# A change to a kernel

A Trainium2 kernel in Tile. Each change is traced through the code before it is run; then its result is given, and at the end why.

## The inputs

From the reference program:

~~~python
D_MODEL = 1024
BATCH = 1
SEQ = 2048
DEPTH = 1
SSM_WIDTH = D_MODEL // 2
SSM_GROUP = 16
SSM_GROUPS = SSM_WIDTH // SSM_GROUP
SSM_STATE = 64
DT_MIN = 1e-3
DT_MAX = 1e-1
LAMBDA_RE_MAX = -1e-4
HGRN_WIDTH = D_MODEL // 2
HGRN_HEAD_DIM = 128
HGRN_HEADS = HGRN_WIDTH // HGRN_HEAD_DIM
HGRN_CHUNK = 64
NORM_EPS = 1e-6
IN_WIDTH = 2 * SSM_WIDTH + 5 * HGRN_WIDTH + 2 * D_MODEL
SPLIT_POINTS = (
    SSM_WIDTH,
    2 * SSM_WIDTH,
    2 * SSM_WIDTH + HGRN_WIDTH,
    2 * SSM_WIDTH + 2 * HGRN_WIDTH,
    2 * SSM_WIDTH + 3 * HGRN_WIDTH,
    2 * SSM_WIDTH + 4 * HGRN_WIDTH,
    2 * SSM_WIDTH + 5 * HGRN_WIDTH,
    2 * SSM_WIDTH + 5 * HGRN_WIDTH + D_MODEL,
)
kernel_name = 'hybrid_s5_hgrn2_gated_block'
~~~

The reference program's inputs, by name, type and shape:

~~~text
x: float32 [1, 2048, 1024]
norm_w: float32 [1, 1024]
w_in: float32 [1, 1024, 5632]
ssm_lambda_re: float32 [1, 32, 64]
ssm_lambda_im: float32 [1, 32, 64]
ssm_b_re: float32 [1, 32, 64, 16]
ssm_b_im: float32 [1, 32, 64, 16]
ssm_c_re: float32 [1, 32, 16, 64]
ssm_c_im: float32 [1, 32, 16, 64]
ssm_d: float32 [1, 32, 16]
ssm_log_dt: float32 [1, 32]
ssm_w_glu: float32 [1, 512, 512]
ssm_b_glu: float32 [1, 512]
hgrn_lb_logits: float32 [2, 512]
hgrn_norm_w: float32 [1, 512]
w_proj_a: float32 [1, 512, 1024]
w_proj_b: float32 [1, 512, 1024]
w_out: float32 [1, 1024, 1024]
final_norm_w: float32 [1024]
~~~

## The kernel

This version passes the check below. Parts that the changes do not touch are left out, as marked.

~~~python
import math
from contextlib import ExitStack
import numpy as np
import concourse.bass as bass
import concourse.tile as tile
from concourse import mybir
from concourse._compat import with_exitstack
from concourse.masks import make_identity
F32 = mybir.dt.float32
F32R = mybir.dt.float32r
I32 = mybir.dt.int32
U8 = mybir.dt.uint8
AF = mybir.ActivationFunctionType
ALU = mybir.AluOpType
PSUM = bass.MemoryType.PSUM
DRAM = bass.MemoryType.DRAM
L = 2048
D = 1024
HALF = 1024
NBLK = 2
G = 32
EPS = 1e-6
SL_U, SL_QF, SL_VO, SL_ZB, SL_ZA, SL_GA, SL_GB = 0, 2, 6, 10, 12, 14, 18
# ... lines 24 to 48 left out
):
    nc = tc.nc
    V = nc.vector
    S = nc.scalar
    P = nc.gpsimd
    mm = nc.tensor.matmul
    const = ctx.enter_context(tc.tile_pool(name="const", bufs=1))
    rp = ctx.enter_context(tc.tile_pool(name="rp", bufs=32))
    wpool = ctx.enter_context(tc.tile_pool(name="wpool", bufs=3))
    yp = ctx.enter_context(tc.tile_pool(name="yp", bufs=8))
    sp = ctx.enter_context(tc.tile_pool(name="sp", bufs=12))
    hp = ctx.enter_context(tc.tile_pool(name="hp", bufs=2))
    psd = ctx.enter_context(tc.tile_pool(name="psd", bufs=4, space=PSUM))
    psc = ctx.enter_context(tc.tile_pool(name="psc", bufs=2, space=PSUM))
    psm = ctx.enter_context(tc.tile_pool(name="psm", bufs=1, space=PSUM))
    pss = ctx.enter_context(tc.tile_pool(name="pss", bufs=1, space=PSUM))
    dram = ctx.enter_context(tc.tile_pool(name="dram", bufs=1, space=DRAM))
    w_d = dram.tile([128, G, 128], F32, name="w_d")
    v_d = dram.tile([128, G, 128], F32, name="v_d")
    m_d = dram.tile([128, G, 128], F32, name="m_d")
    e_d = dram.tile([128, G, 48], F32, name="e_d")
    u_d = [dram.tile([512, 8, 128], F32, name=f"u_d{a}") for a in range(2)]
    y_d = [[dram.tile([128, 4, 128], F32, name=f"y_d{a}_{b}") for b in range(8)] for a in range(2)]
    sg_d = [[dram.tile([128, HALF], F32, name=f"sg_d{a}_{j}") for j in range(16)] for a in range(2)]
    def s2(name):
        return sp.tile([128, 512], F32, name=name, tag="s")
    def y4(name):
        return yp.tile([128, 1024], F32, name=name, tag="y")
    def h2(name, tag):
        return hp.tile([128, 512], F32, name=name, tag=tag)
    def split(raw, hi, lo):
        S.activation(hi, raw, AF.Copy)
        V.tensor_tensor(lo, raw, hi.bitcast(F32), op=ALU.subtract)
    ident = const.tile([128, 128], F32, name="ident")
    make_identity(nc, ident)
    ones = const.tile([128, 128], F32, name="ones")
    P.memset(ones, 1.0)
    masks = const.tile([128, 6, 128], U8, name="masks")
    nw_t = const.tile([128, 8], F32, name="nw_t")
    bg_t = const.tile([128, 4], F32, name="bg_t")
    lb_t = const.tile([128, 2, 4], F32, name="lb_t")
    hnw_t = const.tile([128, 4], F32, name="hnw_t")
    d_t = const.tile([16, G], F32, name="d_t")
    r8 = const.tile([128, G], F32, name="r8")
    h0 = const.tile([128, G], F32, name="h0")
    lbp = const.tile([128, 2, 4], F32, name="lbp")
    carry = const.tile([128, 4, 128], F32, name="carry")
    s_buf = [const.tile([128, 4, 128], F32, name=f"s_buf{i}") for i in range(2)]
    small = const.tile([128, 256], F32, name="small")
    smi = const.tile([128, 64], I32, name="smi")
    nc.sync.dma_start(nw_t, nw)
    cnt = [0]
    def newton_rsqrt(ssq, n, inv_n, y):
        k = cnt[0] % 4
        cnt[0] += 1
        v = small[:, k * 32 : k * 32 + n]
        t = small[:, k * 32 + 16 : k * 32 + 16 + n]
        i = smi[:, k * 16 : k * 16 + n]
        V.tensor_scalar(v, ssq, inv_n, EPS, op0=ALU.mult, op1=ALU.add)
        V.tensor_scalar(i, v.bitcast(I32), 1, None, op0=ALU.logical_shift_right)
        V.tensor_scalar(y.bitcast(I32), i, -1.0, float(0x5F3759DF), op0=ALU.mult, op1=ALU.add)
        for _ in range(3):
            V.tensor_tensor(t, y, y, op=ALU.mult)
            V.scalar_tensor_tensor(t, t, -0.5, v, op0=ALU.mult, op1=ALU.mult)
            V.scalar_tensor_tensor(y, t, 1.5, y, op0=ALU.add, op1=ALU.mult)
    def exp32(x, e, t, ti):
        xc, k, r, p = t
        V.tensor_scalar(xc, x, -87.0, 88.0, op0=ALU.max, op1=ALU.min)
        V.tensor_scalar(k, xc, 1.0 / math.log(2.0), 12582912.0, op0=ALU.mult, op1=ALU.add)
        V.tensor_scalar(k, k, -12582912.0, None, op0=ALU.add)
        V.scalar_tensor_tensor(r, k, -0.693359375, xc, op0=ALU.mult, op1=ALU.add)
        V.scalar_tensor_tensor(r, k, 2.12194440e-4, r, op0=ALU.mult, op1=ALU.add)
        V.tensor_scalar(p, r, 1.0 / 40320, None, op0=ALU.mult)
        for c in (5040, 720, 120, 24, 6, 2, 1):
            V.scalar_tensor_tensor(p, p, 1.0 / c, r, op0=ALU.add, op1=ALU.mult)
        V.tensor_scalar(ti, k, 8388608.0, 127.0 * 8388608.0, op0=ALU.mult, op1=ALU.add)
        V.scalar_tensor_tensor(e, p, 1.0, ti.bitcast(F32), op0=ALU.add, op1=ALU.mult)
        V.scalar_tensor_tensor(e, x, -87.0, e, op0=ALU.is_ge, op1=ALU.mult)
    XH = [[[None] * NBLK for _ in range(8)] for _ in range(2)]
    XL = [[[None] * NBLK for _ in range(8)] for _ in range(2)]
    rst = const.tile([128, 16], F32, name="rst")
    ssx = const.tile([128, 16], F32, name="ssx")
    def norm_stats(a, b):
        t0 = a * HALF + b * 512
        c0 = a * 8 + b * 4
        for i in range(4):
            if a == 0:
                xr = y4(f"xr{a}{b}{i}")
            else:
                xr = wpool.tile([128, 1024], F32, name=f"xr{a}{b}{i}", tag="wr", bufs=2)
            nc.sync.dma_start(xr, xn[t0 + i * 128 : t0 + (i + 1) * 128, :])
            S.activation(xr, xr, AF.Square, accum_out=ssx[:, c0 + i : c0 + i + 1])
        newton_rsqrt(ssx[:, c0 : c0 + 4], 4, 1.0 / D, rst[:, c0 : c0 + 4])
        dg = s2(f"dg{a}{b}")
        for i in range(4):
            V.tensor_scalar(dg[:, i * 128 : (i + 1) * 128], ident, rst[:, c0 + i : c0 + i + 1], None, op0=ALU.mult)
        return dg
    def norm_apply(a, b, dg):
        t0 = a * HALF + b * 512
        ps = pss.tile([128, 512], F32, name=f"psn{a}{b}", tag="pss")
        mm(ps, ones, dg, start=True, stop=True)
        rb = s2(f"rb{a}{b}")
        S.activation(rb, ps, AF.Copy)
        for k in range(8):
            xr = s2(f"xtr{a}{b}{k}")
            nc.sync.dma_start(xr, xt[k, :, t0 : t0 + 512])
            V.scalar_tensor_tensor(xr, xr, nw_t[:, k : k + 1], rb, op0=ALU.mult, op1=ALU.mult)
            xh = rp.tile([128, 512], F32R, name=f"xh{a}{b}{k}", tag="r")
            xl = rp.tile([128, 512], F32R, name=f"xl{a}{b}{k}", tag="r")
            if a == 0 and b == 0 and k % 2 == 1:
                S.activation(xh, xr, AF.Copy)
                P.tensor_tensor(xl, xr, xh.bitcast(F32), op=ALU.subtract)
            else:
                split(xr, xh, xl)
            XH[a][k][b] = xh
            XL[a][k][b] = xl
    def load_w(src, shape, name):
        n = shape[1] * shape[2]
        raw = wpool.tile(shape, F32, name="r" + name, tag="wr", bufs=2)
        nc.sync.dma_start(raw, src)
        hi = wpool.tile(shape, F32R, name="h" + name, tag="wh")
        lo = wpool.tile(shape, F32R, name="l" + name, tag="wl")
        split(raw, hi, lo)
        return hi, lo
    def proj_feat(a, sl, evac, blks=(0, 1)):
        ps = {}
        for kh in range(2):
            hi, lo = load_w(wi[sl, kh], [128, 4, 256], f"w{a}_{sl}_{kh}{blks[0]}")
            for ft in range(2):
                for b in blks:
                    if kh == 0:
                        ps[ft, b] = psd.tile([128, 512], F32, name=f"pd{a}_{sl}_{ft}{b}", tag="psd")
                    o = ps[ft, b]
                    for k in range(4):
                        kk = kh * 4 + k
                        wh = hi[:, k, ft * 128 : (ft + 1) * 128]
                        wl = lo[:, k, ft * 128 : (ft + 1) * 128]
                        mm(o, wh, XH[a][kk][b], start=(kk == 0), stop=False)
                        mm(o, wh, XL[a][kk][b], start=False, stop=False)
                        mm(o, wl, XH[a][kk][b], start=False, stop=(kk == 7))
                    if kh == 1:
                        evac(ft, b, o)
                    yield
    def proj_tok(a, sl, evac):
        w = [load_w(wi[sl, kh], [128, 4, 256], f"w{a}_{sl}_{kh}") for kh in range(2)]
        for b in range(NBLK):
            ps = [None] * 4
            for kh in range(2):
                hi, lo = w[kh]
                for c in range(4):
                    if kh == 0:
                        ps[c] = psd.tile([128, 256], F32, name=f"pt{a}_{sl}_{b}{c}", tag="psd")
                    o = ps[c]
                    for k in range(4):
                        kk = kh * 4 + k
                        xh = XH[a][kk][b][:, c * 128 : (c + 1) * 128]
                        xl = XL[a][kk][b][:, c * 128 : (c + 1) * 128]
                        mm(o, xh, hi[:, k, :], start=(kk == 0), stop=False)
                        mm(o, xh, lo[:, k, :], start=False, stop=False)
                        mm(o, xl, hi[:, k, :], start=False, stop=(kk == 7))
                    if kh == 1:
                        evac(b, c, o)
                    if c % 2 == 1:
                        yield
    def proj_u(a):
        ut = {}
        for b in range(NBLK):
            for i in range(2):
                def evac(ft, b, ps, i=i):
                    f = i * 2 + ft
                    if b == 0:
                        ut[f] = yp.tile([128, 8, 128], F32, name=f"ut{a}{f}", tag="y")
                    S.activation(
                        ut[f][:, :, b * 64 : (b + 1) * 64], ps.rearrange("p (c s) -> p s c", s=8), AF.Copy
                    )
                    if b == 1:
                        nc.sync.dma_start(u_d[a][f * 128 : f * 128 + 128], ut[f])
                yield from proj_feat(a, SL_U + i, evac, (b,))
    def cmul_small(dst_re, dst_im, ar, ai, br, bi, t0, t1, eng):
        eng.tensor_tensor(t0, ar, br, op=ALU.mult)
        eng.tensor_tensor(t1, ai, bi, op=ALU.mult)
        eng.tensor_tensor(dst_re, t0, t1, op=ALU.subtract)
        eng.tensor_tensor(t0, ar, bi, op=ALU.mult)
        eng.tensor_tensor(t1, ai, br, op=ALU.mult)
        eng.tensor_tensor(dst_im, t0, t1, op=ALU.add)
    def small_params():
# ... lines 235 to 244 left out
        mx = small[:, 128:132]
        V.tensor_tensor(mx, lb_t[:, 0, :], lb_t[:, 1, :], op=ALU.max)
        df = small[:, 136:144].rearrange("p (a b) -> p a b", a=2)
        V.tensor_tensor(df, lb_t, mx.unsqueeze(1).to_broadcast([128, 2, 4]), op=ALU.subtract)
# ... lines 249 to 259 left out
    def ssm_build():
        A1 = sp.tile([128, 16, G], F32, name="A1", tag="s")
        A2 = sp.tile([128, 16, G], F32, name="A2", tag="s")
        col = [A1[:, i, :] for i in range(16)] + [A2[:, i, :] for i in range(16)]
        lr, li, dt, em, ar1, ai1, nr, cfr, cfi, den, q0, q1, q2, q3, e8 = col[:15]
        ti = smi[:, 16:48]
        for hh in range(2):
# ... lines 267 to 269 left out
        X1, X2, T1, T2 = [sp.tile([128, G, 16], F32, name=n, tag="s") for n in ("X1", "X2", "T1", "T2")]
# ... lines 271 to 275 left out
        P.tensor_scalar(T2, T2, -1.0, None, op0=ALU.mult)
        exp32(den, dt, (q0, q1, q2, q3), ti)
        V.tensor_scalar(lr, lr, -1e-4, None, op0=ALU.min)
        x = q0
        V.tensor_tensor(x, lr, dt, op=ALU.mult)
        V.tensor_scalar(x, x, -104.0, 1.0 / 256.0, op0=ALU.max, op1=ALU.mult)
        V.tensor_scalar(em, x, 1.0 / 40320, None, op0=ALU.mult)
        for c in (5040, 720, 120, 24, 6, 2, 1):
# ... lines 284 to 286 left out
        V.scalar_tensor_tensor(e8, em, 2.0, em, op0=ALU.add, op1=ALU.mult)
        for _ in range(2):
            V.scalar_tensor_tensor(e8, e8, 2.0, e8, op0=ALU.add, op1=ALU.mult)
        V.tensor_scalar(r8, e8, 1.0, None, op0=ALU.add)
        ya = y4("ang_a")
        yb = y4("ang_b")
        ang, kk, rr, qq = [ya[:, i * 256 : (i + 1) * 256] for i in range(4)]
        sn, cs, tt, cm = [yb[:, i * 256 : (i + 1) * 256] for i in range(4)]
        ang3 = ang.rearrange("p (j g) -> p j g", g=G)
# ... lines 296 to 306 left out
        V.tensor_scalar(rr, rr, 0.25, None, op0=ALU.mult)
        V.tensor_tensor(qq, rr, rr, op=ALU.mult)
# ... lines 309 to 311 left out
        V.scalar_tensor_tensor(sn, sn, 1.0, rr, op0=ALU.add, op1=ALU.mult)
# ... lines 313 to 315 left out
        V.tensor_scalar(cs, cs, 1.0, None, op0=ALU.add)
# ... lines 317 to 324 left out
        s0, k0 = sn3[:, 0, :], cs3[:, 0, :]
        V.tensor_scalar(q1, em, 1.0, None, op0=ALU.add)
        V.tensor_tensor(ar1, q1, k0, op=ALU.mult)
        V.tensor_tensor(ai1, q1, s0, op=ALU.mult)
        V.tensor_tensor(nr, em, k0, op=ALU.mult)
        V.tensor_tensor(nr, nr, cm0, op=ALU.add)
        V.tensor_tensor(q2, lr, lr, op=ALU.mult)
        V.tensor_tensor(q3, li, li, op=ALU.mult)
        V.tensor_tensor(den, q2, q3, op=ALU.add)
        V.reciprocal(den, den)
        V.tensor_tensor(q2, nr, lr, op=ALU.mult)
        V.tensor_tensor(q3, ai1, li, op=ALU.mult)
        V.tensor_tensor(q2, q2, q3, op=ALU.add)
        V.tensor_tensor(cfr, q2, den, op=ALU.mult)
        V.tensor_tensor(q2, ai1, lr, op=ALU.mult)
        V.tensor_tensor(q3, nr, li, op=ALU.mult)
        V.tensor_tensor(q2, q2, q3, op=ALU.subtract)
        V.tensor_tensor(cfi, q2, den, op=ALU.mult)
        AR = sp.tile([128, G, 16], F32, name="AR", tag="s")
        AI = sp.tile([128, G, 16], F32, name="AI", tag="s")
# ... lines 345 to 349 left out
        n = 1
        while n < 8:
            ta = tw[:, 0 : G * n].rearrange("p (g j) -> p g j", j=n)
            tb = tw[:, 512 : 512 + G * n].rearrange("p (g j) -> p g j", j=n)
# ... lines 354 to 364 left out
        EL = yp.tile([128, 2, G, 16], F32, name="EL", tag="y")
        EH = sp.tile([128, 2, G, 8], F32, name="EH", tag="s")
        for E, base, nn in ((EL, 1, 16), (EH, 5, 8)):
# ... lines 368 to 370 left out
            j = base
            while n < nn:
                ta = tw[:, 0 : G * n].rearrange("p (g j) -> p g j", j=n)
                tb = tw[:, 512 : 512 + G * n].rearrange("p (g j) -> p g j", j=n)
# ... lines 375 to 389 left out
        BB = sp.tile([128, G, 16], F32, name="BB", tag="s")
        BS = sp.tile([128, G, 16], F32, name="BS", tag="s")
        shp = [128, G, 16]
        crb = cfr.unsqueeze(2).to_broadcast(shp)
        cib = cfi.unsqueeze(2).to_broadcast(shp)
        t3 = tw[:, 0:512].rearrange("p (g j) -> p g j", j=16)
        P.tensor_tensor(BB, X1, crb, op=ALU.mult)
        P.tensor_tensor(t3, X2, cib, op=ALU.mult)
        P.tensor_tensor(BB, BB, t3, op=ALU.add)
        P.tensor_tensor(BS, X2, crb, op=ALU.mult)
        P.tensor_tensor(t3, X1, cib, op=ALU.mult)
        P.tensor_tensor(BS, BS, t3, op=ALU.subtract)
        yield
        zt = s2("zt")
        P.memset(zt, 0.0)
        for s in range(1, 8):
            for g0 in range(0, G, 8):
                nc.sync.dma_start(
                    m_d[s * 16 : s * 16 + 16, g0 : g0 + 8, 0 : 16 * s],
                    zt[0:16, 0:128].unsqueeze(1).to_broadcast([16, 8, 128])[:, :, 0 : 16 * s],
                )
        for q in range(4):
            gs = slice(q * 8, q * 8 + 8)
            W = yp.tile([128, 8, 8, 16], F32, name=f"W{q}", tag="y")
            C = yp.tile([128, 8, 8, 16], F32, name=f"C{q}", tag="y")
            Tm = yp.tile([128, 8, 8, 16], F32, name=f"Tm{q}", tag="y")
            sh4 = [128, 8, 8, 16]
            pw = lambda A, lo: A[:, gs, lo : lo + 8].unsqueeze(3).to_broadcast(sh4)
            bv = lambda B: B[:, gs, :].unsqueeze(2).to_broadcast(sh4)
            P.tensor_tensor(C, pw(AR, 0), bv(T1), op=ALU.mult)
            P.tensor_tensor(Tm, pw(AI, 0), bv(T2), op=ALU.mult)
            P.tensor_tensor(C, C, Tm, op=ALU.add)
            nc.sync.dma_start(v_d[:, gs, :], C.rearrange("p g t q -> p g (t q)"))
            Tw = yp.tile([128, 8, 8, 16], F32, name=f"Tw{q}", tag="y")
            V.tensor_tensor(W, pw(AR, 8), bv(BB), op=ALU.mult)
            V.tensor_tensor(Tw, pw(AI, 8), bv(BS), op=ALU.mult)
            V.tensor_tensor(W, W, Tw, op=ALU.add)
            KT = yp.tile([16, 8, 128], F32, name=f"KT{q}", tag="y")
            WT = yp.tile([128, 8, 128], F32, name=f"WT{q}", tag="y")
            yield
            for half in range(2):
                ps = pss.tile([128, 4, 128], F32, name=f"psw{q}{half}", tag="pss")
                for j in range(4):
                    g = half * 4 + j
                    nc.tensor.transpose(ps[:, j, :], W[:, g].rearrange("p s q -> p (s q)"), ident)
                S.activation(WT[:, half * 4 : half * 4 + 4, :], ps, AF.Copy)
                ps = pss.tile([16, 4, 128], F32, name=f"psk{q}{half}", tag="pss")
                for j in range(4):
                    g = half * 4 + j
                    mm(ps[:, j, 0:16], BB[:, q * 8 + g, :], T1[:, q * 8 + g, :], start=True, stop=True)
                    mm(ps[:, j, 16:128], BB[:, q * 8 + g, :], C[:, g, 0:7, :].rearrange("p t q -> p (t q)"),
                       start=True, stop=True)
                S.activation(KT[:, half * 4 : half * 4 + 4, :], ps, AF.Copy)
            nc.sync.dma_start(w_d[:, gs, :], WT)
            dd = sp.tile([16, 8, 16], F32, name=f"dd{q}", tag="s")
            sh = [16, 8, 16]
            P.tensor_tensor(dd, ident[0:16, 0:16].unsqueeze(1).to_broadcast(sh),
                            d_t[:, gs].unsqueeze(2).to_broadcast(sh), op=ALU.mult)
            P.tensor_tensor(KT[:, :, 0:16], KT[:, :, 0:16], dd, op=ALU.add)
            for s in range(8):
                nc.sync.dma_start(m_d[s * 16 : s * 16 + 16, gs, 16 * s : 128], KT[:, :, 0 : 128 - 16 * s])
    def ssm_tabs(a, b):
        gs = slice(b * 4, b * 4 + 4)
        E = sp.tile([128, 4, 48], F32, name=f"E{a}{b}", tag="s")
        nc.sync.dma_start(E, e_d[:, gs, :])
        CC = sp.tile([128, 4, 8, 16], F32, name=f"CC{a}{b}", tag="s")
        SS = sp.tile([128, 4, 8, 16], F32, name=f"SS{a}{b}", tag="s")
        T = sp.tile([128, 4, 8, 16], F32, name=f"T{a}{b}", tag="s")
        sh = [128, 4, 8, 16]
        lr_ = E[:, :, 0:16].unsqueeze(2).to_broadcast(sh)
        li_ = E[:, :, 16:32].unsqueeze(2).to_broadcast(sh)
        hr_ = E[:, :, 32:40].unsqueeze(3).to_broadcast(sh)
        hi_ = E[:, :, 40:48].unsqueeze(3).to_broadcast(sh)
        P.tensor_tensor(CC, lr_, hr_, op=ALU.mult)
        P.tensor_tensor(T, li_, hi_, op=ALU.mult)
        P.tensor_tensor(CC, CC, T, op=ALU.subtract)
        V.tensor_tensor(SS, lr_, hi_, op=ALU.mult)
        T_ = sp.tile([128, 4, 8, 16], F32, name=f"T_{a}{b}", tag="s")
        V.tensor_tensor(T_, li_, hr_, op=ALU.mult)
        V.tensor_tensor(SS, SS, T_, op=ALU.add)
        U = yp.tile([128, 2, 4, 128], F32, name=f"UW{a}{b}", tag="y")
        VM = yp.tile([128, 2, 4, 128], F32, name=f"VM{a}{b}", tag="y")
        src = u_d[a][b * 64 : b * 64 + 64].rearrange("(g p) s c -> s p g c", p=16)
        for s in range(8):
            nc.sync.dma_start(U[s * 16 : s * 16 + 16, 0], src[s])
        nc.sync.dma_start(U[:, 1], w_d[:, gs, :])
        nc.sync.dma_start(VM[:, 0], v_d[:, gs, :])
        nc.sync.dma_start(VM[:, 1], m_d[:, gs, :])
        return CC, SS, T, T_, U[:, 0], U[:, 1], VM[:, 0], VM[:, 1]
    def ssm_batch(a, b, tabs):
        gs = slice(b * 4, b * 4 + 4)
        CC, SS, T, T_, U, Wt, Vt, Mt = tabs
        C2 = CC.rearrange("p g a b -> p g (a b)")
        S2 = SS.rearrange("p g a b -> p g (a b)")
        ps = pss.tile([128, 4, 128], F32, name=f"psg{a}{b}", tag="pss")
        for j in range(4):
            mm(ps[:, j, :], Wt[:, j, :], U[:, j, :], start=True, stop=True)
        t1 = T.rearrange("p g a b -> p g (a b)")
        t2 = T_.rearrange("p g a b -> p g (a b)")
        V.tensor_tensor(t1, ps, C2, op=ALU.mult)
        V.tensor_tensor(t2[0:64], ps[64:128], S2[64:128], op=ALU.mult)
        V.tensor_tensor(t2[64:128], ps[0:64], S2[0:64], op=ALU.mult)
        V.tensor_tensor(t1, t1, t2, op=ALU.add)
        if a == 0:
            p0 = None
        else:
            p0 = small[:, 192 + (b % 2) * 16 : 196 + (b % 2) * 16]
            p1 = small[:, 200 + (b % 2) * 16 : 204 + (b % 2) * 16]
            hv = h0[:, gs]
            V.tensor_tensor(p0, hv, C2[:, :, 1], op=ALU.mult)
            V.tensor_tensor(p1[0:64], hv[64:128], S2[64:128, :, 1], op=ALU.mult)
            V.tensor_tensor(p1[64:128], hv[0:64], S2[0:64, :, 1], op=ALU.mult)
            V.tensor_tensor(p0, p0, p1, op=ALU.subtract)
        for j in range(4):
            g = b * 4 + j
            V.tensor_tensor_scan(
                t2[:, j, :], r8[:, g : g + 1].to_broadcast([128, 128]), t1[:, j, :],
                0.0 if a == 0 else p0[:, j : j + 1], op0=ALU.mult, op1=ALU.add,
            )
        V.tensor_tensor(t1, t2, C2, op=ALU.mult)
        t3 = sp.tile([128, 4, 128], F32, name=f"t3{a}{b}", tag="s")
        V.tensor_tensor(t3[0:64], t2[64:128], S2[64:128], op=ALU.mult)
        V.tensor_tensor(t3[64:128], t2[0:64], S2[0:64], op=ALU.mult)
        Hs = t2
        if a == 0:
            P.memset(Hs[:, :, 0:1], 0.0)
        else:
            P.tensor_copy(Hs[:, :, 0], hv)
        V.tensor_tensor(Hs[:, :, 1:128], t1[:, :, 0:127], t3[:, :, 0:127], op=ALU.subtract)
        if a == 0:
            V.tensor_tensor(h0[:, gs], t1[:, :, 127], t3[:, :, 127], op=ALU.subtract)
        yield
        py = pss.tile([128, 4, 128], F32, name=f"psy{a}{b}", tag="pss")
        for j in range(4):
            mm(py[:, j, :], Mt[:, j, :], U[:, j, :], start=True, stop=False)
            mm(py[:, j, :], Vt[:, j, :], Hs[:, j, :], start=False, stop=True)
        Yt = t1
        S.activation(Yt, py, AF.Copy)
        nc.sync.dma_start(y_d[a][b], Yt)
        yield
    def ssm(a, q0, q1):
        tabs = ssm_tabs(a, q0)
        prev = None
        for q in range(q0, q1):
            g = ssm_batch(a, q, tabs)
            next(g)
            yield
            if prev is not None:
                next(prev)
                yield
            if q + 1 < q1:
                tabs = ssm_tabs(a, q + 1)
            prev = g
        yield
        next(prev)
        yield
    YA = [[None] * 4 for _ in range(2)]
    YB = [[None] * 4 for _ in range(2)]
    def zb_pair(a, i):
        def evac(ft, b, ps):
            h = i * 2 + ft
            if b == 0:
                YB[a][h] = y4(f"yb{a}{h}")
            y = YB[a][h][:, b * 512 : (b + 1) * 512]
            S.activation(y, ps, AF.Sigmoid)
            V.scalar_tensor_tensor(y, ps, hnw_t[:, h : h + 1], y, op0=ALU.mult, op1=ALU.mult)
        yield from proj_feat(a, SL_ZB + i, evac)
    st_prev = [None]
    HT = {}
    def head_proj(a, h):
        Ft = [h2(f"F{a}{h}{b}", "F") for b in range(NBLK)]
        Qt = [h2(f"Q{a}{h}{b}", "Q") for b in range(NBLK)]
        def evac(ft, b, ps):
            if ft == 0:
                S.activation(Qt[b], ps, AF.Sigmoid)
                V.tensor_tensor(Qt[b], Qt[b], ps, op=ALU.mult)
            else:
                S.activation(Ft[b], ps, AF.Sigmoid)
                V.tensor_scalar(Ft[b], Ft[b], lbp[:, 1, h : h + 1], lbp[:, 0, h : h + 1], op0=ALU.mult, op1=ALU.add)
        yield from proj_feat(a, SL_QF + h, evac)
        Vt = [h2(f"V{a}{h}{b}", "V") for b in range(NBLK)]
        Og = [h2(f"O{a}{h}{b}", "O") for b in range(NBLK)]
        def evac2(b, c, ps):
            S.activation(Vt[b][:, c * 128 : (c + 1) * 128], ps[:, 0:128], AF.Copy)
            S.activation(Og[b][:, c * 128 : (c + 1) * 128], ps[:, 128:256], AF.Sigmoid)
        HT[a, h] = (Ft, Qt, Vt, Og)
        yield from proj_tok(a, SL_VO + h, evac2)
    ssq = const.tile([128, 16], F32, name="ssq")
    rso = const.tile([128, 16], F32, name="rso")
    OO = {}
    def ch(t, c):
        return t[:, c * 128 : (c + 1) * 128]
    def hgrn_block(a, h, b):
# ... lines 583 to 585 left out
        K = h2("K" + n, "K")
# ... lines 587 to 592 left out
        for lv in range(9):
            if lv <= 7:
                ps = psc.tile([128, 4, 128], F32, name=f"sc{n}_{lv}", tag="psc")
# ... lines 596 to 611 left out
            else:
                ps = psm.tile([128, 512], F32, name=f"pk{n}", tag="psm")
                for c in range(4):
                    nc.tensor.transpose(ch(ps, c), ch(K, c), ident)
                KT = h2("KT" + n, "x")
# ... lines 617 to 620 left out
            elif lv <= 7:
# ... lines 622 to 632 left out
                m *= 2
            yield
        ps = psm.tile([128, 512], F32, name=f"pv{n}", tag="psm")
        for c in range(4):
            mm(ch(ps, c), ch(KT, c), ch(Vv, c), start=True, stop=True)
        st = h2("st" + n, "st")
        pv = None if (a == 0 and b == 0) else (carry[:, h, :] if b == 0 else st_prev[0])
        prevs = []
        for c in range(4):
            prevs.append(pv)
            if pv is None:
                V.tensor_copy(ch(st, c), ch(ps, c))
            else:
                V.scalar_tensor_tensor(ch(st, c), pv, tot[:, c : c + 1], ch(ps, c), op0=ALU.mult, op1=ALU.add)
            pv = ch(st, c)
        st_prev[0] = pv
        if a == 0 and b == NBLK - 1:
            P.tensor_copy(carry[:, h, :], pv)
        yield
        ps = psm.tile([128, 512], F32, name=f"po{n}", tag="psm")
        for c in range(4):
            mm(ch(ps, c), Sb[:, c, :], ch(Vv, c), start=True, stop=(prevs[c] is None))
            if prevs[c] is not None:
                mm(ch(ps, c), ch(Q, c), prevs[c], start=False, stop=True)
        oo = h2("oo" + n, "oo")
        V.tensor_tensor(oo, ps, O, op=ALU.mult)
        OO[a, h, b] = oo
        jk = h2("jk" + n, "x")
        for c in range(4):
            i = o8 + b * 4 + c
            S.activation(ch(jk, c), ch(oo, c), AF.Square, accum_out=ssq[:, i : i + 1])
        yield
    def hgrn_core(a, h):
        o8 = (h % 2) * 8
        gens = [hgrn_block(a, h, b) for b in range(NBLK)]
        for st in range(11):
            for b in range(NBLK):
                next(gens[b])
                yield
        newton_rsqrt(ssq[:, o8 : o8 + 8], 8, 1.0 / 128, rso[:, o8 : o8 + 8])
    def hgrn_fin(a, h):
        o8 = (h % 2) * 8
        for b in range(NBLK):
            ys = h2(f"ys{a}{h}{b}", "x")
            for c in range(4):
                i = o8 + b * 4 + c
                V.tensor_scalar(ch(ys, c), ch(OO[a, h, b], c), rso[:, i : i + 1], None, op0=ALU.mult)
            ps = psm.tile([128, 512], F32, name=f"py{a}{h}{b}", tag="psm")
            for c in range(4):
                nc.tensor.transpose(ch(ps, c), ch(ys, c), ident)
            y = YB[a][h][:, b * 512 : (b + 1) * 512]
            V.tensor_tensor(y, y, ps, op=ALU.mult)
            yield
    GE = 2.0 * math.sqrt(2.0 / math.pi)
    def gelu(a, i):
        ya = y4(f"ya{a}{i}")
        YA[a][i] = ya
        yy = wpool.tile([128, 8, 128], F32, name=f"yy{a}{i}", tag="ev", bufs=2)
        for g in range(8):
            src = y_d[a][i * 2 + g // 4][:, g % 4, :]
            nc.sync.dma_start(yy[g * 16 : g * 16 + 16], src.rearrange("(t p) c -> p t c", p=16))
        S.activation(ya.rearrange("p (c t) -> p t c", t=8), yy, AF.Copy)
        q = yy.rearrange("p t c -> p (t c)")
        S.activation(q, ya, AF.Square)
        V.tensor_scalar(q, q, 0.044715, 1.0, op0=ALU.mult, op1=ALU.add)
        P.tensor_tensor(q, q, ya, op=ALU.mult)
        S.activation(q, q, AF.Sigmoid, scale=GE)
        P.tensor_tensor(ya, ya, q, op=ALU.mult)
    def glu(a):
        GH = {}
        w = [load_w(wg[i], [128, 4, 256], f"g{a}{i}") for i in range(2)]
        for b in range(NBLK):
            for k in range(4):
                gh = sp.tile([128, 512], F32R, name=f"gh{a}{b}{k}", tag="s")
                gl = sp.tile([128, 512], F32R, name=f"gl{a}{b}{k}", tag="s")
                split(YA[a][k][:, b * 512 : (b + 1) * 512], gh, gl)
                GH[k] = (gh, gl)
            for j in range(4):
                hi, lo = w[j // 2]
                ps = psd.tile([128, 512], F32, name=f"pg{a}{b}{j}", tag="psd")
                fs = slice((j % 2) * 128, (j % 2) * 128 + 128)
                for k in range(4):
                    gh, gl = GH[k]
                    mm(ps, hi[:, k, fs], gh, start=(k == 0), stop=False)
                    mm(ps, hi[:, k, fs], gl, start=False, stop=False)
                    mm(ps, lo[:, k, fs], gh, start=False, stop=(k == 3))
                t = s2(f"gs{a}{b}{j}")
                S.activation(t, ps, AF.Sigmoid, bias=bg_t[:, j : j + 1])
                yn = YA[a][j][:, b * 512 : (b + 1) * 512]
                P.tensor_tensor(yn, yn, t, op=ALU.mult)
                yield
    def za_proj(a, i):
        def evac(ft, b, ps):
            t = s2(f"za{a}{i}{ft}{b}")
            S.activation(t, ps, AF.Sigmoid)
            V.tensor_tensor(t, t, ps, op=ALU.mult)
            yn = YA[a][i * 2 + ft][:, b * 512 : (b + 1) * 512]
            P.tensor_tensor(yn, yn, t, op=ALU.mult)
        yield from proj_feat(a, SL_ZA + i, evac)
    def gate(a, br, i):
        tt = {}
        def evac(ft, b, ps):
            if b == 0:
                tt[ft] = wpool.tile([128, 1024], F32, name=f"sg{a}{i}{br}{ft}", tag="ev", bufs=2)
            S.activation(tt[ft][:, b * 512 : (b + 1) * 512], ps, AF.Sigmoid)
            if b == 1:
                nc.sync.dma_start(sg_d[a][br * 8 + i * 2 + ft], tt[ft])
        yield from proj_feat(a, (SL_GA, SL_GB)[br] + i, evac)
    def y_split(a, b):
        bs = slice(b * 512, b * 512 + 512)
        YH, YL = [], []
        for k in range(8):
            y = (YA[a][k] if k < 4 else YB[a][k - 4])[:, bs]
            yh = rp.tile([128, 512], F32R, name=f"yh{a}{b}{k}", tag="r")
            yl = rp.tile([128, 512], F32R, name=f"yl{a}{b}{k}", tag="r")
            split(y, yh, yl)
            YH.append(yh)
            YL.append(yl)
        return YH, YL
    def merge(a, b, ys, ms):
        bs = slice(b * 512, b * 512 + 512)
        YH, YL = ys
        MH, ML = ms
        for jj in range(4):
            wa = load_w(wp[0, jj], [128, 4, 256], f"pa{a}{b}{jj}")
            wb = load_w(wp[1, jj], [128, 4, 256], f"pb{a}{b}{jj}")
            for f in range(2):
# ... lines 760 to 762 left out
                for br, (hi, lo) in ((0, wa), (1, wb)):
                    sg = s2(f"sgl{a}{b}{j}{br}")
                    nc.sync.dma_start(sg, sg_d[a][br * 8 + j][:, bs])
                    ps = psd.tile([128, 512], F32, name=f"pp{a}{b}{j}{br}", tag="psd")
                    for k in range(4):
                        yh, yl = YH[br * 4 + k], YL[br * 4 + k]
                        mm(ps, hi[:, k, fs], yh, start=(k == 0), stop=False)
                        mm(ps, hi[:, k, fs], yl, start=False, stop=False)
                        mm(ps, lo[:, k, fs], yh, start=False, stop=(k == 3))
                    V.tensor_tensor(sg, sg, ps, op=ALU.mult)
                    res.append(sg)
                P.tensor_tensor(res[0], res[0], res[1], op=ALU.add)
                if b == 1:
                    mh = rp.tile([128, 512], F32R, name=f"mh{a}{b}{j}", tag="r")
                    ml = rp.tile([128, 512], F32R, name=f"ml{a}{b}{j}", tag="r")
                else:
                    tg = ("F", "Q", "V", "O", "K", "t", "x", "oo")[j]
                    mh = hp.tile([128, 512], F32R, name=f"mh{a}{b}{j}", tag=tg)
                    ml = hp.tile([128, 512], F32R, name=f"ml{a}{b}{j}", tag=tg)
                split(res[0], mh, ml)
                MH.append(mh)
                ML.append(ml)
                yield
    def out_proj(a, b, ms):
        MH, ML = ms
# ... lines 788 to 793 left out
        for nh in range(2):
            if nh == 1:
                yield
            ps = [None] * 4
            for kp in range(4):
                hi, lo = load_w(wo[nh, kp], [128, 2, 512], f"o{a}{b}{nh}{kp}")
                for tt in range(4):
                    if kp == 0:
                        ps[tt] = psd.tile([128, 512], F32, name=f"pf{a}{b}{nh}{tt}", tag="psd")
                    ts_ = slice(tt * 128, tt * 128 + 128)
                    for k in range(2):
                        kk = kp * 2 + k
                        mm(ps[tt], MH[kk][:, ts_], hi[:, k, :], start=(kk == 0), stop=False)
                        mm(ps[tt], MH[kk][:, ts_], lo[:, k, :], start=False, stop=False)
                        mm(ps[tt], ML[kk][:, ts_], hi[:, k, :], start=False, stop=(kk == 7))
                    if kp == 3:
                        xr = h2(f"xr{a}{b}{nh}{tt}", "st")
                        nc.sync.dma_start(xr, xn[t0 + tt * 128 : t0 + tt * 128 + 128, nh * 512 : nh * 512 + 512])
                        hh = s2(f"hh{a}{b}{nh}{tt}")
                        V.tensor_tensor(hh, xr, ps[tt], op=ALU.add)
                        hs[nh, tt] = hh
                        S.activation(xr, hh, AF.Square, accum_out=fss[:, nh * 4 + tt : nh * 4 + tt + 1])
        fw = []
        for nh in range(2):
            fw.append(s2(f"fw{a}{b}{nh}"))
            nc.sync.dma_start(fw[nh], fnw[0:1, nh * 512 : nh * 512 + 512].partition_broadcast(128))
        step = 1 if last else 4
        for t1 in range(0, 4, step):
            V.tensor_tensor(fs4[:, t1 : t1 + step], fss[:, t1 : t1 + step], fss[:, 4 + t1 : 4 + t1 + step], op=ALU.add)
            newton_rsqrt(fs4[:, t1 : t1 + step], step, 1.0 / D, frs[:, t1 : t1 + step])
            for tt in range(t1, t1 + step):
                for nh in range(2):
                    hh = hs[nh, tt]
                    V.scalar_tensor_tensor(hh, hh, frs[:, tt : tt + 1], fw[nh], op0=ALU.mult, op1=ALU.mult)
                    nc.sync.dma_start(out[t0 + tt * 128 : t0 + tt * 128 + 128, nh * 512 : nh * 512 + 512], hh)
    def run(*gens):
        for g in gens:
            for _ in g:
                pass
    def seq(*gens):
        for g in gens:
            yield from g
    def weave(dense, nd, side, ns, lead=0):
        done = 0
        for i in range(nd):
            next(dense, None)
            want = min(ns, max(0, (i + 1 - lead)) * ns // max(1, nd - lead))
            while done < want:
                next(side, None)
                done += 1
        run(dense, side)
    with tc.manual_schedule(engines={mybir.EngineType.PE}):
        dg0 = norm_stats(0, 0)
        norm_apply(0, 0, dg0)
        dg1 = norm_stats(0, 1)
        for a in range(2):
            pu = proj_u(a)
            for _ in range(4):
                next(pu)
            norm_apply(a, 1, dg1)
            run(pu)
            if a == 0:
                small_params()
                build = ssm_build()
                next(build)
            run(head_proj(a, 0))
            weave(seq(gate(a, 0, 0), gate(a, 1, 0), zb_pair(a, 0)), 24, hgrn_core(a, 0), 22)
            if a == 0:
                weave(head_proj(a, 1), 16, seq(hgrn_fin(a, 0), build), 7, 2)
            else:
                weave(head_proj(a, 1), 16, hgrn_fin(a, 0), 2, 2)
            weave(seq(gate(a, 0, 1), gate(a, 1, 1), zb_pair(a, 1)), 24, hgrn_core(a, 1), 22)
            weave(head_proj(a, 2), 16, seq(hgrn_fin(a, 1), ssm(a, 0, 4)), 11, 2)
            weave(seq(gate(a, 0, 2), gate(a, 1, 2), gate(a, 0, 3)), 24, hgrn_core(a, 2), 22)
            weave(head_proj(a, 3), 16, seq(hgrn_fin(a, 2), ssm(a, 4, 8)), 11, 2)
            for i in range(4):
                gelu(a, i)
            weave(seq(gate(a, 1, 3), glu(a), za_proj(a, 0)), 24, hgrn_core(a, 3), 22)
            weave(za_proj(a, 1), 8, hgrn_fin(a, 3), 2, 4)
            y0 = y_split(a, 0)
            y1 = y_split(a, 1)
            m0, m1 = ([], []), ([], [])
            run(merge(a, 0, y0, m0))
            g1 = merge(a, 1, y1, m1)
            next(g1)
            next(g1)
            o0 = out_proj(a, 0, m0)
            next(o0)
            run(g1)
            if a == 0:
                dg0 = norm_stats(1, 0)
                dg1 = norm_stats(1, 1)
            run(o0)
            if a == 0:
                norm_apply(1, 0, dg0)
            run(out_proj(a, 1, m1))
_OUTS = [((1, L, D), "float32")]
def _prepare(inp):
    f = lambda n: np.ascontiguousarray(np.asarray(inp[n]))
    c = np.ascontiguousarray
    x = f("x")[0]
    w = f("w_in")[0]
    cols = {"u": 0, "za": 512, "q": 1024, "f": 1536, "i": 2048, "og": 2560, "zb": 3072, "ga": 3584, "gb": 4608}
    def two(n, i, n2=None, i2=None):
        if n2 is None:
            return [w[:, cols[n] + i * 256 : cols[n] + i * 256 + 256]]
        return [w[:, cols[n] + i * 128 : cols[n] + i * 128 + 128], w[:, cols[n2] + i * 128 : cols[n2] + i * 128 + 128]]
    parts = []
    for i in range(2):
        parts += two("u", i)
    for h in range(4):
        parts += two("q", h, "f", h)
    for h in range(4):
# ... lines 907 to 945 left out
def kernel(**inputs):
# ... lines 947 to 950 left out
    for name, a in _prepare(inputs).items():
        arrays[f"in_{name}_dram"] = a
        args.append(nc.dram_tensor(f"in_{name}_dram", a.shape, mybir.dt.from_np(a.dtype), kind="ExternalInput").ap())
    o = nc.dram_tensor("out_0_dram", (L, D), F32, kind="ExternalOutput")
# ... lines 955 to 960 left out
~~~

## The check

Each version is built for the chip and then run in the instruction-level simulator with its race detector on. The run must end, and the outputs must be finite and agree with the reference within bounds. A version can fail by a data race, a semaphore race, a deadlock, NaN or inf, wrong values, a read of memory that it has not written, or a refusal by the build. The simulator fills memory that was never written with NaN and refuses most reads of bytes that still belong to an earlier tile. Tile gives a tile its slot at its first write; tiles of one tag take their slots in the order in which the code first writes them, while other ready work may be reordered; a deadlock over slots is found when the kernel is built.

## Change 1, to the kernel above

~~~diff
--- before.py
+++ after.py
@@ -135,7 +135,7 @@
             if a == 0:
                 xr = y4(f"xr{a}{b}{i}")
             else:
-                xr = wpool.tile([128, 1024], F32, name=f"xr{a}{b}{i}", tag="wr", bufs=2)
+                xr = wpool.tile([128, 1024], F32, name=f"xr{a}{b}{i}", tag="ev", bufs=2)
             nc.sync.dma_start(xr, xn[t0 + i * 128 : t0 + (i + 1) * 128, :])
             S.activation(xr, xr, AF.Square, accum_out=ssx[:, c0 + i : c0 + i + 1])
         newton_rsqrt(ssx[:, c0 : c0 + 4], 4, 1.0 / D, rst[:, c0 : c0 + 4])
@@ -426,13 +426,13 @@
             V.tensor_tensor(W, W, Tw, op=ALU.add)
             KT = yp.tile([16, 8, 128], F32, name=f"KT{q}", tag="y")
             WT = yp.tile([128, 8, 128], F32, name=f"WT{q}", tag="y")
-            yield
             for half in range(2):
                 ps = pss.tile([128, 4, 128], F32, name=f"psw{q}{half}", tag="pss")
                 for j in range(4):
                     g = half * 4 + j
                     nc.tensor.transpose(ps[:, j, :], W[:, g].rearrange("p s q -> p (s q)"), ident)
                 S.activation(WT[:, half * 4 : half * 4 + 4, :], ps, AF.Copy)
+                yield
                 ps = pss.tile([16, 4, 128], F32, name=f"psk{q}{half}", tag="pss")
                 for j in range(4):
                     g = half * 4 + j
@@ -440,6 +440,7 @@
                     mm(ps[:, j, 16:128], BB[:, q * 8 + g, :], C[:, g, 0:7, :].rearrange("p t q -> p (t q)"),
                        start=True, stop=True)
                 S.activation(KT[:, half * 4 : half * 4 + 4, :], ps, AF.Copy)
+                yield
             nc.sync.dma_start(w_d[:, gs, :], WT)
             dd = sp.tile([16, 8, 16], F32, name=f"dd{q}", tag="s")
             sh = [16, 8, 16]
@@ -463,10 +464,10 @@
         P.tensor_tensor(CC, lr_, hr_, op=ALU.mult)
         P.tensor_tensor(T, li_, hi_, op=ALU.mult)
         P.tensor_tensor(CC, CC, T, op=ALU.subtract)
-        V.tensor_tensor(SS, lr_, hi_, op=ALU.mult)
+        P.tensor_tensor(SS, lr_, hi_, op=ALU.mult)
         T_ = sp.tile([128, 4, 8, 16], F32, name=f"T_{a}{b}", tag="s")
-        V.tensor_tensor(T_, li_, hr_, op=ALU.mult)
-        V.tensor_tensor(SS, SS, T_, op=ALU.add)
+        P.tensor_tensor(T_, li_, hr_, op=ALU.mult)
+        P.tensor_tensor(SS, SS, T_, op=ALU.add)
         U = yp.tile([128, 2, 4, 128], F32, name=f"UW{a}{b}", tag="y")
         VM = yp.tile([128, 2, 4, 128], F32, name=f"VM{a}{b}", tag="y")
         src = u_d[a][b * 64 : b * 64 + 64].rearrange("(g p) s c -> s p g c", p=16)
@@ -528,6 +529,9 @@
         nc.sync.dma_start(y_d[a][b], Yt)
         yield
     def ssm(a, q0, q1):
+        def done(q):
+            for i in {1: (0,), 3: (1,), 7: (2, 3)}.get(q, ()):
+                gelu(a, i)
         tabs = ssm_tabs(a, q0)
         prev = None
         for q in range(q0, q1):
@@ -536,12 +540,14 @@
             yield
             if prev is not None:
                 next(prev)
+                done(q - 1)
                 yield
             if q + 1 < q1:
                 tabs = ssm_tabs(a, q + 1)
             prev = g
         yield
         next(prev)
+        done(q1 - 1)
         yield
     YA = [[None] * 4 for _ in range(2)]
     YB = [[None] * 4 for _ in range(2)]
@@ -695,9 +701,9 @@
         q = yy.rearrange("p t c -> p (t c)")
         S.activation(q, ya, AF.Square)
         V.tensor_scalar(q, q, 0.044715, 1.0, op0=ALU.mult, op1=ALU.add)
-        P.tensor_tensor(q, q, ya, op=ALU.mult)
+        V.tensor_tensor(q, q, ya, op=ALU.mult)
         S.activation(q, q, AF.Sigmoid, scale=GE)
-        P.tensor_tensor(ya, ya, q, op=ALU.mult)
+        V.tensor_tensor(ya, ya, q, op=ALU.mult)
     def glu(a):
         GH = {}
         w = [load_w(wg[i], [128, 4, 256], f"g{a}{i}") for i in range(2)]
@@ -833,6 +839,15 @@
     def seq(*gens):
         for g in gens:
             yield from g
+    def mix(g1, n1, g2, n2):
+        done = 0
+        for i in range(n1):
+            next(g1, None)
+            yield
+            while done < (i + 1) * n2 // n1:
+                next(g2, None)
+                done += 1
+                yield
     def weave(dense, nd, side, ns, lead=0):
         done = 0
         for i in range(nd):
@@ -859,16 +874,18 @@
             run(head_proj(a, 0))
             weave(seq(gate(a, 0, 0), gate(a, 1, 0), zb_pair(a, 0)), 24, hgrn_core(a, 0), 22)
             if a == 0:
-                weave(head_proj(a, 1), 16, seq(hgrn_fin(a, 0), build), 7, 2)
+                weave(head_proj(a, 1), 16, seq(hgrn_fin(a, 0), build), 19, 2)
+                weave(seq(gate(a, 0, 1), gate(a, 1, 1), gate(a, 0, 2)), 24, hgrn_core(a, 1), 22)
+                weave(head_proj(a, 2), 16, seq(hgrn_fin(a, 1), ssm(a, 0, 3)), 9, 2)
+                weave(seq(gate(a, 1, 2), gate(a, 0, 3), gate(a, 1, 3)), 24, mix(hgrn_core(a, 2), 22, ssm(a, 3, 5), 5), 27)
+                weave(head_proj(a, 3), 16, seq(ssm(a, 5, 8)), 7, 2)
             else:
-                weave(head_proj(a, 1), 16, hgrn_fin(a, 0), 2, 2)
-            weave(seq(gate(a, 0, 1), gate(a, 1, 1), zb_pair(a, 1)), 24, hgrn_core(a, 1), 22)
-            weave(head_proj(a, 2), 16, seq(hgrn_fin(a, 1), ssm(a, 0, 4)), 11, 2)
-            weave(seq(gate(a, 0, 2), gate(a, 1, 2), gate(a, 0, 3)), 24, hgrn_core(a, 2), 22)
-            weave(head_proj(a, 3), 16, seq(hgrn_fin(a, 2), ssm(a, 4, 8)), 11, 2)
-            for i in range(4):
-                gelu(a, i)
-            weave(seq(gate(a, 1, 3), glu(a), za_proj(a, 0)), 24, hgrn_core(a, 3), 22)
+                weave(head_proj(a, 1), 16, seq(hgrn_fin(a, 0), ssm(a, 0, 3)), 9, 2)
+                weave(seq(gate(a, 0, 1), gate(a, 1, 1), gate(a, 0, 2)), 24, hgrn_core(a, 1), 22)
+                weave(head_proj(a, 2), 16, seq(hgrn_fin(a, 1), ssm(a, 3, 6)), 9, 2)
+                weave(seq(gate(a, 1, 2), gate(a, 0, 3), gate(a, 1, 3)), 24, hgrn_core(a, 2), 22)
+                weave(head_proj(a, 3), 16, ssm(a, 6, 8), 5, 2)
+            weave(seq(zb_pair(a, 1), glu(a), za_proj(a, 0)), 24, mix(hgrn_core(a, 3), 22, hgrn_fin(a, 2), 2), 24)
             weave(za_proj(a, 1), 8, hgrn_fin(a, 3), 2, 4)
             y0 = y_split(a, 0)
             y1 = y_split(a, 1)
~~~

### Trace

1. The hunks, in order.
 - `norm_stats`: `xr` for a=1 moves from `tag="wr"` to `tag="ev"`, both bufs=2 in `wpool`.
 - `ssm_build`: one yield per q becomes four. PSUM tag "pss", one slot.
 - `ssm_tabs`: three ops on `SS` and `T_` move from V to P. SBUF tag "s".
 - `ssm`: `done(q)` issues `gelu`, which touches tags "y" and "ev" and reads `y_d`.
 - `gelu`: two multiplies move from P to V, on `q` and `ya`.
 - `mix`: a new generator.
 - Schedule: the build weave grows to 19 steps, `ssm` is split 3/2/3 or 3/3/2, `zb_pair(a, 1)` moves late, and `hgrn_fin(a, 2)` moves inside `hgrn_core(a, 3)`. Tags "y", "oo", "x" and "psm", and the array `rso`, are touched.

2. `norm_stats`, a=1. Is "ev" still held when `xr` is wanted? Its users are `yy` and `sg`. Every `sg` tile ends with the DMA into `sg_d`, and every `yy` ends inside `gelu`; all are issued before `merge`. The shape is 1024 floats per partition on both tags, so no space grows. Each `xr` is read only by the `AF.Square` that follows. It closes.

3. `ssm_build` yields. After the weave, fin takes 2 of the 19 steps and leaves 17 for build. Four quarters give 4*4 = 16 yields, and the 17th next runs the tail of q=3. `run(dense, side)` would drain any rest. `psw` is evacuated by `S.activation(WT...)` before the yield, and `psk` by `S.activation(KT...)` before the next one, so the single "pss" slot is never held across a yield. "y" holds YB0 and YB1 plus W, C, Tm, Tw, KT, WT: 2+6 = 8 of 8. It closes.

4. Engine moves. Do the ops moved to P meet PSUM? `SS`, `T_` and the `E` views are all tiles of `sp`, which is SBUF, so they are legal on GPSIMD. In `gelu`, `q` is a view of `yy` and `ya` is in `yp`; V may use both. Each core's elementwise share lies in its own partitions, and Tile adds the semaphores. It closes.

5. Does `gelu` run before its `y_d` exists? `gelu(a, i)` reads `y_d[a][2i]` and `y_d[a][2i+1]`.
 - `ssm(0,0,3)`: on trip q=2, `next(prev)` stores y_d[1], then `done(1)` runs gelu 0.
 - `ssm(0,3,5)`: on trip q=4, `next(prev)` stores y_d[3], then `done(3)` runs gelu 1.
 - `ssm(0,5,8)`: the tail stores y_d[7], then `done(7)` runs gelu 2 and 3.
 - For a=1, ranges (0,3), (3,6), (6,8) reach the same points.
 The order closes.

6. The "y" count with `ya` early. At the tail of q=7 there are YB0, YB1, ya0, ya1 and U/VM for batches 6 and 7, so 4+4 = 8. The `UW`/`VM` pairs then end, ya2 and ya3 take two slots, and `zb_pair(a, 1)` brings YB2 and YB3: 8 again. It closes.

7. Is `YB[a][2]` present when `hgrn_fin(a, 2)` multiplies it? `zb_pair(a,1)` yields 2*2*2 = 8 times and evacuates in steps 5 to 8. `mix(hgrn_core(a, 3), 22, hgrn_fin(a, 2), 2)` calls fin when `(i + 1) * 2 // 22` exceeds `done`: at i=10 it is 1, and at i=21 it is 2. The weave takes one side step per dense step, so the first fin is side step 12, after dense step 12. YB2 exists by then. It closes.

8. Does the second fin call come in time for the tag "oo"? `hp` has bufs=2. `oo(a,2,0)` and `oo(a,2,1)` fill both slots and stay live until `V.tensor_scalar(ch(ys, c), ch(OO[a, h, b], c), ...)` reads them.
 `hgrn_block` yields nine times in the `lv` loop, once after `st`, and once at the end. The 11th next thus contains `oo = h2("oo" + n, "oo")` and its write. In `hgrn_core` this is st=10: b=0 is core step 21 (i=20) and b=1 is core step 22 (i=21).
 - After core step 11: fin reads `oo(a,2,0)`, and that slot is released.
 - Core step 21: `oo(a,3,0)` takes that slot.
 - Core step 22: `oo(a,3,1)` needs the slot of `oo(a,2,1)`, whose reader has not been issued in code.
 - Only after `next(g1, None)` at i=21 does `next(g2, None)` emit fin for b=1.
 So the write of `oo(a,3,1)` waits for a read that stands later in the code.

9. Can the scheduler pull that read forward, since only PE is manually scheduled? The reader writes `ys(a,2,1)`, tag "x", whose first write must follow those of earlier "x" tiles in code order. Core step 22 also holds `jk = h2("jk" + n, "x")`, first written by `S.activation(ch(jk, c), ch(oo, c), AF.Square, ...)`, which reads `oo(a,3,1)`.
 The cycle: `oo(a,3,1)` waits for release of `oo(a,2,1)`; that waits for `ys(a,2,1)`; that waits for the first write of `jk(a,3,1)`; that reads `oo(a,3,1)`. Every link is in printed lines. Lines 583 to 592 and 596 to 632 of `hgrn_block` are partly left out, but additional "x" or "oo" tiles there would not remove any link. The cycle stands on every schedule, first for a=0.

10. Does the tail of `hgrn_core` run under `mix`? It yields 22 times, and `newton_rsqrt(ssq..., rso...)` stands after the loop, reached by a 23rd next. `mix` calls `next(g1, None)` exactly n1=22 times and then ends; `run(side)` drains `mix`, not `g1`. So for (0,2), (0,3) and (1,3) `rso` is never updated. `hgrn_fin(0, 2)` reads `rso[:, 0:8]` left by head 0, and `hgrn_fin(a, 3)` reads `rso[:, 8:16]` left by head 1. Those values are finite and belong to another head, which would give wrong values if the kernel ran.

11. The `ssm(a, 3, 5)` part of `mix`: q=3 yields once, q=4 twice, the tail twice, so 5 yields, and `done(4)` precedes the last. Nothing is lost there.

12. Weighing. The slot cycle over "oo" and "x" in step 9 is met while the kernel is built, before any value is computed. The missing `newton_rsqrt` of step 10 would yield wrong values, but only in a kernel that gets as far as running. The forecast is a deadlock found at build, with wrong values as the fault behind it.

Verdict before the run: it deadlocks (chance of passing: 2 in 100).

### Result

The version deadlocked.

~~~text
DeadlockException: Deadlock detected!
Tile yh000_5682 (needed by I-5684, InstActivation from kernel.py::80) is waiting for a slot of tag 'r' of pool 'rp' (bufs=32); all of that tag's slots are held by xh000_205, xh001_212, xh002_219, xh003_226, xh004_233, xh005_240, xh006_247, xh007_254, xh010_360, xh011_367, xh012_374, xh013_381, xh014_388, xh015_395, xh016_402, xh017_409, xl000_206, xl001_213, xl002_220, xl003_227, xl004_234, xl005_241, xl006_248, xl007_255, xl010_361, xl011_368, xl012_375, xl013_382, xl014_389, xl015_396, xl016_403, xl017_410.
Tile oo031_5498 (needed by I-5499, InstTensorTensor from kernel.py::664) is waiting for a slot of tag 'oo' of pool 'hp' (bufs=2); all of that tag's slots are held by oo021_4292, oo030_5466.
Tile xr0002_6304 (needed by I-6305, InstDMACopy from kernel.py::817) is waiting for a slot of tag 'st' of pool 'hp' (bufs=2); all of that tag's slots are held by xr0000_6282, xr0001_6293.
Tile hpb000_5754 (needed by I-5756, InstActivation from kernel.py::80) is waiting for a slot of tag 'wh' of pool 'wpool' (bufs=3); all of that tag's slots are held by hpa000_5748, hw0_13_00_5534, hw0_13_10_5592.
Tile rpb001_5838 (needed by I-5839, InstDMACopy from kernel.py::168) is waiting for a slot of tag 'wr' of pool 'wpool' (bufs=2); all of that tag's slots are held by rpa001_5832, rpb000_5752.
If the tiles on a line above must be live at the same time, raise bufs= for their tag or give some of them another tag.
  line 973, in kernel: with tile.TileContext(nc) as tc:
~~~

## Trying a fix

Steps 8 and 9 found it: `oo031_5498` waits while `oo021_4292` and `oo030_5466` hold both slots. The second `hgrn_fin(a, 2)` step must precede core step 22. Step 10's missing 23rd `next` needs a drain in `mix`; the other tags' waits follow.

~~~diff
--- before.py
+++ after.py
@@ -849,4 +849,5 @@
                 done += 1
                 yield
+        run(g1, g2)
     def weave(dense, nd, side, ns, lead=0):
         done = 0
@@ -886,5 +887,5 @@
                 weave(seq(gate(a, 1, 2), gate(a, 0, 3), gate(a, 1, 3)), 24, hgrn_core(a, 2), 22)
                 weave(head_proj(a, 3), 16, ssm(a, 6, 8), 5, 2)
-            weave(seq(zb_pair(a, 1), glu(a), za_proj(a, 0)), 24, mix(hgrn_core(a, 3), 22, hgrn_fin(a, 2), 2), 24)
+            weave(seq(zb_pair(a, 1), glu(a), za_proj(a, 0)), 24, mix(hgrn_core(a, 3), 22, hgrn_fin(a, 2), 4), 26)
             weave(za_proj(a, 1), 8, hgrn_fin(a, 3), 2, 4)
             y0 = y_split(a, 0)
~~~

With a count of 4, fin runs after core steps 6 and 11, so both old `oo` tiles are read before steps 21 and 22. The first fin is side step 7, after dense step 7, when both halves of `YB[a][2]` exist. `KT` takes tag "x" only from step 17. The drain computes `rso` before its reader. The risk is an "x" tile in the left-out level lines, or a value fault hidden so far. Chance of passing: 86 in 100.

The patched version passed the check.

The run confirms that the patched version passes the check; it was not run on a chip. The patch cures the fault, and the program now also runs the tail of `hgrn_core`. It gives up some of the spread: `hgrn_fin(a, 2)` ends after core step 11. Neither hunk was tested alone, so the need for the drain rests on the code.

## Why change 1 failed

The rule that decides the case comes from the check's text and the code: tiles of one tag are first written in code order, and a slot returns only after its holder's last access, here a read. A reader that stands later in the code cannot come forward if its own output waits, through another tag, for the blocked write. The link through "x" is read from the code, since the message does not name it.

A second rule concerns values: code after a generator's last yield runs only on one more `next`.

In the earlier kernel `hgrn_fin(a, 2)` ended before `hgrn_core(a, 3)` began, and `weave` drained each core itself through `run(dense, side)`.

On a chip. The build stops while the instructions are being ordered, so no program exists and nothing reaches a chip.

The trace in hindsight. Steps 8 and 9 decided it: step 8 found both holders that the message prints, and step 9 supplied the return path through "x". Step 6 misplaces its peak: the `U`/`VM` tiles of batch 6 are last read by `next(prev)` in the trip q=7, before the tail, so the count of 8 belongs to that trip; its conclusion stands. Step 9 noted the left-out lines of `hgrn_block`, but its links stand in printed lines. Step 10 found a second fault, the lost `newton_rsqrt`. The failing build never got that far, so no run showed its wrong values. The patched version does not have it, since `run(g1, g2)` now drains both generators. The printed holders settle that the "oo" cycle is first met at a=0.

To carry over. When a stage that reads the previous head's tiles is woven into the next head's generator, compute the trip of its last step. Check that it precedes the write that needs the same slot or, where it stands later in the code, that nothing it needs or writes waits for that write, through its scratch tag's order for instance. Also check that code after a generator's last yield still runs when a mixer calls it a fixed number of times.
